# A change to a kernel

A Trainium2 kernel in raw Bass. Each change is traced through the code before it is run; then its result is given, and at the end why.

## The inputs

From the reference program:

~~~python
D_MODEL = 1024
BATCH = 1
SEQ = 256
DEPTH = 1
GRID_W = 64
CTX_LEN = 256
HEAD_DIM = 64
N_Q_HEADS = 8
N_KV_HEADS = 2
Q_PER_KV = N_Q_HEADS // N_KV_HEADS
ATTN_WIDTH = N_Q_HEADS * HEAD_DIM
KV_WIDTH = N_KV_HEADS * HEAD_DIM
WINDOW = 128
BLOCK = 128
ROPE_BASE = 10000.0
ROPE_PAIRS = HEAD_DIM // 4
CONV_WIDTH = D_MODEL // 2
CONV_K = 3
PEER_HEADS = 8
PEER_KEY_DIM = 256
PEER_N_KEYS = 128
PEER_N_EXPERTS = PEER_N_KEYS * PEER_N_KEYS
PEER_TOPK = 16
PEER_CHUNK = 128
N_MOD = 6
EPS = 1e-6
NEG_INF = -1e30
PROJ_SIZES = (ATTN_WIDTH, KV_WIDTH, KV_WIDTH, CONV_WIDTH, CONV_WIDTH, CONV_WIDTH, D_MODEL, D_MODEL)
PROJ_WIDTH = sum(PROJ_SIZES)
PROJ_SPLITS = tuple(int(s) for s in np.cumsum(PROJ_SIZES)[:-1])
KV_START = ATTN_WIDTH
KV_END = ATTN_WIDTH + 2 * KV_WIDTH
DEPTH_2 = 2
N_HEADS = 16
N_KV_HEADS_2 = 4
ROT_DIM = HEAD_DIM // 4
ROPE_THETA = 500000.0
MOBA_BLOCK = 256
MOBA_TOPK = 3
MOBA_QCHUNK = 32
D_FF = 2816
CONV_W = 3
N_A = DEPTH_2 // 2
N_B = DEPTH_2 - N_A
def setup_inputs(seed=0):
    out = dict(first_inputs(seed))
    for name, value in second_inputs(seed + 1).items():
        if name != "x":
            out[name + "_2"] = value
    return out
def setup_inputs(seed=0):
    import zlib
    import numpy as np
    out = dict(_drawn_inputs(seed))
    spreads = {}
    factors = {'attn_sink': 8.0,
     'attn_norm_2': 8.0,
     'kv_norm_2': 8.0,
     'sinks_b_2': 61.225,
     'ffn_norm_2': 4.712,
     'conv_b_2': 8.0,
     'final_norm_2': 8.316}
    for name, (base, spread) in spreads.items():
        noise = np.random.default_rng([zlib.crc32(name.encode()), seed]).standard_normal(out[name].shape)
        drawn = base * np.exp(spread * noise) if base else spread * noise
        out[name] = jnp.asarray(drawn.astype(out[name].dtype))
    for name, factor in factors.items():
        out[name] = (out[name] * factor).astype(out[name].dtype)
    return out
~~~

## The kernel

This version passes the check below. Parts that the changes do not touch are left out, as marked.

~~~python
from contextlib import ExitStack
import numpy as np
import concourse.bass as bass
from concourse import mybir
F32 = mybir.dt.float32
F32R = mybir.dt.float32r
U32 = mybir.dt.uint32
I32 = mybir.dt.int32
ALU = mybir.AluOpType
ACT = mybir.ActivationFunctionType
AX = mybir.AxisListType
P = 128
T = 256
TB = T // P
D = 1024
KT = D // P
# ... lines 17 to 28 left out
DOT_TILES = list(range(2 * KT, 3 * KT)) + list(range(4 * KT, 5 * KT)) + list(range(3 * KT, 4 * KT)) + list(range(5 * KT, 6 * KT))
# ... lines 30 to 38 left out
FF_TILES = D_FF // P
FF_STEPS = FF_TILES // 2
CONV_W = 3
LAYERS = 2
SLOTS = 3
CHUNK = 2048
# ... lines 45 to 57 left out
C_MEAN = C_ONES + P
C_FREQ = C_MEAN + P
C_EPS = C_FREQ + 1
# ... lines 61 to 68 left out
C_END = C_MASK + 10 * P
ALIGN = 8
V_C = 0
V_BMOD = 16
# ... lines 73 to 76 left out
V_KVN = V_CONV1 + CONV_W * CONV_TILES
V_FINAL2 = V_KVN + KT
# ... lines 79 to 82 left out
V_END = V_CONVW + LAYERS * CONV_W * 2 * FF_TILES
# ... lines 84 to 88 left out
        quarter, half = HD // 4, HD // 2
# ... lines 90 to 117 left out
        self.eng, self.sem, self.n = eng, sem, 0
        self.before = 0
# ... lines 120 to 133 left out
def build(nc, a, out):
    ctx = ExitStack()
    with ctx:
        def sb(name, shape, dt=F32):
            return ctx.enter_context(nc.sbuf_tensor(name, shape, dt))
        def sem(name):
            return ctx.enter_context(nc.semaphore(name))
        const = sb("const", [P, C_END])
        vcol = sb("vcol", [P, V_END])
# ... lines 143 to 149 left out
        c_row = sb("c_row", [P, D])[:, :]
# ... lines 151 to 154 left out
        rcol = sb("rcol", [P, TB])[:, :]
# ... lines 156 to 158 left out
        (wlow,) = over(("wlow", [P, SLOTS, CHUNK], F32R))
        wring = sb("wring", [P, SLOTS, CHUNK])
        head_sc, hits = over(("head_sc", [P, TB, PEER_HEADS, 2 * N_KEYS], F32), ("hits", [P, 2, TOPK, TOPK], F32))
        whigh = sb("whigh", [P, SLOTS, CHUNK], F32R)
        g_high, g_low = over(("g_high", [P, FF_TILES, T], F32R), ("g_low", [P, FF_TILES, T], F32R))
# ... lines 164 to 168 left out
        xT = sb("xT", [P, KT, T])
        hT = sb("hT", [P, KT, T])
        cT = sb("cT", [P, KT, T])
        a_high, a_low = over(("a_high", [P, KT, T], F32R), ("a_low", [P, KT, T], F32R))
        tok_a = sb("tok_a", [P, TB, D])
        tok_b = sb("tok_b", [P, TB, D])
# ... lines 175 to 178 left out
        lowered = sb("lowered", [P, 2, TB, 8])
        expsum = sb("expsum", [P, 2, TB, 8])
        sinkexp = sb("sinkexp", [P, 2, TB, 8])
        inverse = sb("inverse", [P, TB, 8])
        tmp = sb("tmp", [P, 2, 2 * T])
        diag = sb("diag", [P, DIAGS, P])
        coef = sb("coef", [P, 4])
# ... lines 186 to 195 left out
        experts = sb("experts", [P, TB, CHOSEN], U32)
        share = sb("share", [P, TB, CHOSEN])
        dots = sb("dots", [P, TB, CHOSEN])
# ... lines 199 to 204 left out
        banks = ctx.enter_context(nc.psum_tensor("banks", [P, 8, 512], F32))
# ... lines 206 to 217 left out
        v2 = arena[:, 2 * KT * T:3 * KT * T].rearrange("p (b n) -> p b n", b=TB)
# ... lines 219 to 225 left out
        ring += [t[:, :, :].rearrange("p b d -> p (b d)") for t in (tok_a, tok_b)]
        keysT = cT[:, :, :].rearrange("p k t -> p (k t)").rearrange("p (h n) -> p h n", n=P)
        mod_sum = spare[:, 0:len(MODS_DVE) * 2 * WIDE].rearrange("p (n s w) -> p n s w", n=len(MODS_DVE), s=2)
        dot_tiles = [region(4, 56 * T), region(4, 60 * T), hT[:, 0:4, :], hT[:, 4:8, :]]
        dot_tiles = [t.rearrange("p k t -> p (k t)") for t in dot_tiles]
        z_high, z_low = c_high[:, 0:4, :], c_low[:, 0:4, :]
        o_high, o_low = c_high[:, 4:8, :], c_low[:, 4:8, :]
        mod_early = [arena[:, i * CHUNK:(i + 1) * CHUNK].rearrange("p (k n) -> p k n", k=KT) for i in range(MODS_EARLY)]
# ... lines 234 to 239 stand in the diff
        averaging = const[:, C_MEAN:C_MEAN + P]
        ident_in, const_in = sem("ident_in"), sem("const_in")
        vec_in, more_in = sem("vec_in"), sem("more_in")
        x_in, ctx_in, keys_in = sem("x_in"), sem("ctx_in"), sem("keys_in")
        landed = [sem(f"landed{s}") for s in range(SLOTS)]
        cond_ready = sem("cond_ready")
        norm_squares, norm_sums, norm_root = sem("norm_squares"), sem("norm_sums"), sem("norm_root")
        gain_ready, ratio_ready = sem("gain_ready"), sem("ratio_ready")
        scale_ready, x_scaled = sem("scale_ready"), sem("x_scaled")
# ... lines 249 to 262 left out
        w_rounded, w_split = sem("w_rounded"), sem("w_split")
# ... lines 264 to 268 left out
        final_ready = sem("final_ready")
# ... lines 270 to 276 left out
        x_part = sem("x_part")
# ... lines 278 to 286 left out
        acc_ready, acc_turned, acc_read = sem("acc_ready"), sem("acc_turned"), sem("acc_read")
        proj2_made, proj2_read = sem("proj2_made"), sem("proj2_read")
        rot2_made, roped2 = sem("rot2_made"), sem("roped2")
        dup2_made, dup2_read = sem("dup2_made"), sem("dup2_read")
        wo_made, wo_read = sem("wo_made"), sem("wo_read")
        gate_made, value_made = sem("gate_made"), sem("value_made")
        gate_begun, value_begun = sem("gate_begun"), sem("value_begun")
# ... lines 294 to 300 stand in the diff
        group_count = [0]
        quad_count = [0, 0]
        finish_count = [0]
        TURN, WEIGH, BACK = 2, 4, 6
        FIRST_SLOT = 10
        def attention_plan(which):
            heads, each = ((HEADS_1, 2), (HEADS_2, 4), (HEADS_2, 4))[which]
# ... lines 308 to 310 left out
            for half in range(heads // 8):
                for qb in range(TB):
# ... lines 313 to 323 left out
            if which == 0:
                plan.update(q=q1, k=lambda h: kdup1[:, h // 4, :], v=v1, vcol=lambda h: (h // 4) * HD, o=o1)
            elif which == 1:
                plan.update(q=q2, k=lambda h: k2[:, h // 2, :], v=v2, vcol=lambda h: h * HD, o=o2)
            else:
                plan.update(q=q2, k=lambda h: kdup2[:, h // 4, :], v=v2, vcol=lambda h: (h // 4) * HD, o=o2)
# ... lines 330 to 346 left out
            else:
                plan["at"] = {FIRST_SLOT + 2 * n: g for n, g in enumerate(groups)}
                plan["slots"] = max(plan["at"]) + BACK + 2
                for slot in range(plan["slots"]):
# ... lines 351 to 398 left out
        for l in range(LAYERS):
# ... lines 400 to 406 left out
            wo_chunks.append([add(chunk_of((a["w_o_a_2"], a["w_o_b_2"])[l], i), (wo_made, 4 * l + i + 1))
                              for i in range(4)])
            first = splits
            up0 = l * 2 * FF_STEPS
            gate = add(chunk_of(a["w_up_2"], up0), (gate_made, l * FF_STEPS + 1))
            value = add(chunk_of(a["w_up_2"], up0 + FF_STEPS), (value_made, l * FF_STEPS + 1))
            slots = [gate["slot"], value["slot"], len_of_ring[0] % SLOTS]
            ffn_plan.append(dict(slots=slots, fills=[fills[slots[0]] - 1, fills[slots[1]] - 1, fills[slots[2]]],
                                 split=first))
            len_of_ring[0] += 2
            fills[slots[0]] += FF_STEPS
            fills[slots[1]] += FF_STEPS - 1
            fills[slots[2]] += FF_STEPS - 1
            splits += 3 * FF_STEPS - 2
# ... lines 421 to 427 left out
        def ffn_split(l, kind, i, last=False):
            base = 2 * ffn_plan[l]["split"]
            if kind == "down":
                return base + 4 + 6 * i + (0 if last else 4)
            return base + (0 if kind == "gate" else 2) + (6 * i - 2 if not isinstance(i, int) or i > 0 else 0)
        block = ctx.enter_context(nc.Block())
        @block.sync
        def _(sp):
            held = [None] * SLOTS
            def load(slot, src, used):
                if held[slot] is not None:
                    sp.wait_ge(*held[slot])
                sp.dma_start(wring[:, slot, :], src).then_inc(landed[slot], 16)
                held[slot] = used
            def load_mod(i):
                sp.dma_start(mod_early[i].rearrange("p k n -> p (k n)"), chunk_of(a["w_mod"], i)).then_inc(mod_in[i], 16)
            for i in range(3):
                load_mod(i)
            sp.dma_start(xT[:, :, :].rearrange("p k t -> p (k t)"), a["x"]).then_inc(x_in, 16)
            load_mod(3)
            sp.dma_start(c_row, a["c_rows"]).then_inc(c_row_in, 16)
            for i in range(4, MODS_EARLY):
                load_mod(i)
            sp.dma_start(cT[:, :, :].rearrange("p k t -> p (k t)"), a["ctx"]).then_inc(ctx_in, 16)
# ... lines 452 to 455 left out
            sp.dma_start(const[:, C_EARLY:], a["const"][:, C_EARLY:]).then_inc(const_in, 16)
            for l in range(LAYERS + 1):
                while at < len(chunks):
                    c = chunks[at]
                    if c is in_chunks[5]:
                        sp.wait_ge(h_ready, normed(1))
                        sp.dma_start(cT[:, :, :].rearrange("p k t -> p (k t)"), a["peer_sub_keys"]).then_inc(keys_in, 16)
                    if c is proj2_chunks[0][0]:
                        sp.wait_ge(row_in[(ROWS - 1) % RING], 16 * ((ROWS - 1) // RING + 1))
                    load(c["slot"], c["src"], c["used"])
                    at += 1
                    if l < LAYERS and c["used"][0] is value_made:
                        break
                if l == LAYERS:
                    break
                f0, slots = l * FF_STEPS, ffn_plan[l]["slots"]
                def ffn_up(i):
                    for s, made in ((0, gate_made), (1, value_made)):
                        cols = a["w_up_2"][bass.ds(i * P + (2 * l + s) * FF_STEPS * P, P), :]
                        load(slots[s], cols, (made, i + (f0 + 1)))
                def ffn_down(i, slot=slots[2]):
                    rows = a["w_down_2"][bass.ds(i * P + l * FF_STEPS * P, P), :]
                    load(slot, rows, (down_made, i + (f0 + 1)))
                ffn_up(1)
                ffn_down(0)
                with sp.Fori(2, FF_STEPS) as i:
                    held[slots[0]], held[slots[1]] = (gate_made, i + f0), (value_made, i + f0)
                    held[slots[2]] = (down_made, i + (f0 - 1))
                    ffn_up(i)
                    ffn_down(i - 1)
                held[slots[0]], held[slots[1]] = (gate_made, f0 + FF_STEPS), (value_made, f0 + FF_STEPS)
# ... lines 487 to 493 stand in the diff
        def _(pe):
            high_low = ((a_high, a_low), (c_high, c_low), (f_high, f_low))
            def passes(dst, w, x, k, first, last, w_moves=False):
                (wh, wl), (xh, xl) = w, x
                for n, (l, r) in enumerate(((wh, xh), (wh, xl), (wl, xh))):
                    if w_moves:
                        l, r = r, l
                    mm = nc.tensor.matmul(dst, l(k), r(k), start=first and n == 0, stop=last and n == 2)
                return mm
            def tile_pair(bank, c, operand, coming=None, only=(0, 1), columns=0):
                for j in only:
                    if columns % 2 == 0:
                        half = j if c["kts"] == KT else columns // 2
                        if j == 0 or c["kts"] == KT:
                            pe.wait_ge(w_split, 2 * c["split"] + half + 1)
                    at = (columns + j) * P
                    wh, wl = (t[:, c["slot"], :].rearrange("p (k n) -> p k n", k=c["kts"])[:, :, at:at + P]
                              for t in (whigh, wlow))
                    for k in range(c["kts"]):
                        if coming is not None and j == only[0] and k % 2 == 0:
                            pe.wait_ge(coming[0], coming[1] + k // 2 + 1)
                        mm = passes(banks[:, bank, j * T:(j + 1) * T],
                                    (lambda k: wh[:, k, :], lambda k: wl[:, k, :]),
# ... lines 517 to 528 left out
            def token_major(dst, c, operand, tb, lo, width):
                for k in range(KT):
                    mm = passes(dst, tuple((lambda k, t=t: t[:, c["slot"], :].rearrange("p (k n) -> p k n", k=KT)
                                            [:, k, lo:lo + width]) for t in (whigh, wlow)),
                                tuple((lambda k, t=t: t[:, k, tb * P:(tb + 1) * P]) for t in operand),
# ... lines 534 to 536 left out
            norms = 0
            def norm_sum(src=hT):
                nonlocal norms
                for k in range(KT):
                    if k % 2 == 0:
                        pe.wait_ge(norm_squares, (norms * KT + k) // 2 + 1)
                    mm = nc.tensor.matmul(norm_bank(norms), averaging, src[:, k, :], start=(k == 0),
                                          stop=(k == KT - 1))
                mm.then_inc(norm_sums, 1)
                norms += 1
            def scale_columns(which):
                pe.wait_ge(scale_ready, which + 1)
                for b in range(TB):
# ... lines 550 to 552 left out
            def mod_turn(p):
                pe.wait_ge(mod_row_read, p + 1)
                for j in range(2):
                    t = 2 * MODS_PE[p] + j
                    mm = nc.tensor.transpose(banks[:, 7, 2 * t:2 * t + 2], mod_row[:, p % 2, j * P:(j + 1) * P],
                                             ident[0:2, 0:2])
# ... lines 559 to 586 left out
            pe.wait_ge(norm_squares, KT)
            norm_sum(ctx_squares)
            def key_value(j, half):
                c = in_chunks[0]
                wh, wl = (t[:, c["slot"], :].rearrange("p (k n) -> p k n", k=KT)[:, :, half * P:(half + 1) * P]
                          for t in (whigh, wlow))
                pe.wait_ge(w_split, 2 * c["split"] + half + 1)
# ... lines 594 to 641 left out
                        mm = nc.tensor.matmul(banks[:, g["bank"], (h % 8) * HD:(h % 8 + 1) * HD],
                                              probsT[:, e % 4, b * P:(b + 1) * P],
                                              plan["v"][:, kb, plan["vcol"](h):plan["vcol"](h) + HD],
                                              start=(kb == 0), stop=(kb == blocks - 1))
# ... lines 646 to 653 left out
            def attention(which):
                plan = plans[which]
                groups = plan["groups"]
                def wo_part(g, half):
# ... lines 658 to 660 left out
                    for j in range(2):
                        pe.wait_ge(w_split, 2 * c["split"] + j + 1)
# ... lines 663 to 684 left out
                for g in range(4):
                    if g == 3:
                        wo_part(3, 0)
                    wo_part(g, 1).then_inc(wo_made, 1)
# ... lines 689 to 763 left out
            def turn_h2(g):
                if g >= 2:
                    pe.wait_ge(h2_read, g - 1)
                for j in range(4):
                    kt = 4 * (g % 2) + j
# ... lines 769 to 785 left out
            def turn_back(b):
# ... lines 787 to 789 left out
                for g in range(2):
                    for j in range(4):
                        kt = 4 * g + j
                        mm = nc.tensor.transpose(banks[:, g, j * P:(j + 1) * P], peer_acc[:, b, kt * P:(kt + 1) * P],
                                                 ident)
                    mm.then_inc(acc_turned, 1)
            for n in range(ROWS):
                b, k = divmod(n, CHOSEN)
                pe.wait_ge(diag_ready, n + 1)
                for half in range(2):
                    mm = nc.tensor.matmul(banks[:, 2 + 2 * b + half, :], diag[:, n % DIAGS, :],
                                          ring[n % RING][:, D + half * 512:D + (half + 1) * 512],
# ... lines 802 to 815 left out
            for l in range(LAYERS):
                pending = []
                def rotate():
# ... lines 819 to 825 left out
                    nc.tensor.matmul(banks[:, 3 + r % 2, :], const[:, C_ROT2:C_ROT2 + P], raw[:, r % 2, :],
                                     start=True, stop=True).then_inc(rot2_made, 1)
                    r += 1
                for (kind, c), chunk in zip(proj2[l], proj2_chunks[l]):
# ... lines 830 to 837 left out
                    if kind == "v":
                        pe.wait_ge(w_split, 2 * chunk["split"] + 2)
                        if c == 0:
                            scale_columns(l)
                        for b in range(TB):
# ... lines 843 to 846 left out
                    if norm is not None and norm != 5:
                        norm_sum()
                        if l == 0:
                            norm_sum(cT)
# ... lines 851 to 855 left out
                if l == 1:
                    pe.wait_ge(roped2, 9)
                    pe.wait_ge(rcol_read, 2)
                    for kv in range(KV_HEADS_2):
                        nc.tensor.matmul(banks[:, 6 + kv // 2, (kv % 2) * T:(kv % 2 + 1) * T],
                                         const[:, C_DUP + (kv % 2) * P:C_DUP + (kv % 2 + 1) * P], k2[:, kv // 2, :],
# ... lines 862 to 866 left out
                slots, f0 = ffn_plan[l]["slots"], l * FF_STEPS
                def ffn_up(i, first=False):
                    for s, made, taken in ((0, gate_made, gate_taken), (1, value_made, value_taken)):
                        if not (first and l == 0):
                            pe.wait_ge(taken, i + f0)
                        for j in range(2):
                            pe.wait_ge(w_split, ffn_split(l, ("gate", "value")[s], i) + (j + 1))
                            wh, wl = (t[:, slots[s], :].rearrange("p (k n) -> p k n", k=KT)[:, :, j * P:(j + 1) * P]
                                      for t in (whigh, wlow))
                            for k in range(KT):
                                if first and s == 0 and j == 0 and k % 2 == 0:
                                    pe.wait_ge(h_ready, normed((3, 6)[l], k + 2))
                                mm = passes(banks[:, 4 + s, j * T:(j + 1) * T],
                                            (lambda k: wh[:, k, :], lambda k: wl[:, k, :]),
                                            (lambda k: f_high[:, k, :], lambda k: f_low[:, k, :]), k, k == 0,
                                            k == KT - 1)
# ... lines 883 to 895 stand in the diff
                                                      w[:, t * P:(t + 1) * P], g,
# ... lines 897 to 925 stand in the diff
            act.dma_start(const[:, 0:C_EARLY], a["const"][:, 0:C_EARLY]).then_inc(ident_in, 16)
            act.dma_start(vcol[:, P:], a["vectors"][:, P:V_END]).then_inc(more_in, 16)
            act.dma_start(sinks, a["vectors"][:, V_END:]).then_inc(more_in, 16)
            act.dma_start(posi, a["positions_2"]).then_inc(more_in, 16)
            def copy(dst, src):
                return nc.scalar.activation(dst, src, ACT.Copy)
            def flat(v):
                return v.rearrange("p k t -> p (k t)")
            def round_weights(slot, kts, landed_value):
# ... lines 935 to 937 left out
                for src, dst in zip(half_views(slot, kts, wring), half_views(slot, kts, whigh)):
# ... lines 939 to 944 left out
            norms = 0
            def square(src, ready, count, step=1, dst=hT):
                nonlocal norms
                if norms >= 1:
                    act.wait_ge(norm_sums, norms)
                for g in range(4):
                    act.wait_ge(ready, count + (g + 1) * step)
                    nc.scalar.activation(dst[:, 2 * g:2 * g + 2, :], src[:, 2 * g:2 * g + 2, :],
                                         ACT.Square).then_inc(norm_squares, 1)
                norms += 1
            def sqrt(norm):
                act.wait_ge(norm_sums, norm + 1)
                nc.scalar.activation(root[:, norm % 2, :], norm_bank(norm), ACT.Sqrt,
                                     bias=const[:, C_EPS:C_EPS + 1]).then_inc(norm_root, 1)
            def square_x(norm):
                square(xT, x_part, 0)
                sqrt(norm)
            def round_gained(part, gain, high):
                for g in range(4):
                    act.wait_ge(x_part, part + g + 1)
                    for k in (2 * g, 2 * g + 1):
                        ins = nc.scalar.activation(high[:, k, :], xT[:, k, :], ACT.Copy, scale=gain[:, k:k + 1])
                    ins.then_inc(h_rounded, 1)
            def columns_out(which):
                act.wait_ge(rcol_made, which + 1)
                copy(rcol, banks[:, 7, 0:TB]).then_inc(rcol_read, 1)
# ... lines 971 to 976 left out
            nc.scalar.activation(csil[:, :, :].rearrange("p k s -> p s k"),
                                 vcol[:, V_C:V_C + 16].rearrange("p (s k) -> p s k", s=2), ACT.Silu).then_inc(cond_ready, 1)
            for p in range(ROWS_1):
                if p == 1:
                    square(xT, x_in, 16, step=0)
# ... lines 982 to 986 left out
                if p == 5:
                    act.wait_ge(mod_rows, 1)
                    square(cT, ctx_in, 16, step=0, dst=ctx_squares)
                rows_out(p)
            round_next()
            def shift(dst, count, group, which, high=None):
                for k in range(KT):
                    act.wait_ge(scaled, count + k + 1)
                    ins = nc.scalar.activation(dst[:, k, :], dst[:, k, :], ACT.Identity,
                                               bias=mod[:, group * KT + k, which:which + 1])
# ... lines 997 to 1004 left out
            shift(hT, 0, 0, 0, a_high)
            round_next()
            sqrt(1)
            shift(cT, KT, 0, 1, c_high)
# ... lines 1009 to 1014 left out
            def exps(g):
                width = g["blocks"] * P
                act.wait_ge(max_ready, g["n"] + 1)
                for j, h in enumerate(g["heads"]):
                    part = scores[:, g["n"] % 2, j * width:(j + 1) * width]
                    nc.scalar.activation(part, part, ACT.Exp, bias=lowered[:, g["half"], g["qb"], h % 8:h % 8 + 1],
                                         accum_out=expsum[:, g["half"], g["qb"], h % 8:h % 8 + 1]
# ... lines 1022 to 1105 left out
            def scores_out(h):
                act.wait_ge(ps_made, h + 1)
                copy(head_sc[:, :, h, :], banks[:, 4 + h % 2, :].rearrange("p (b n) -> p b n", b=TB)).then_inc(ps_read, 1)
# ... lines 1109 to 1127 left out
            def spread(n):
# ... lines 1129 to 1135 left out
                nc.scalar.activation(c, dot, ACT.Copy, scale=share[:, b, k:k + 1]).then_inc(coef_ready, 1)
# ... lines 1137 to 1139 left out
                nc.scalar.activation(diag[:, n % DIAGS, :], ident, ACT.Copy, scale=c).then_inc(diag_ready, 1)
# ... lines 1141 to 1162 left out
            for l in range(LAYERS):
                if l == 0:
# ... lines 1165 to 1168 left out
                    square(xT, x_part, 4)
                    norms += 1
                    for g in range(4):
                        for k in (2 * g, 2 * g + 1):
                            ins = nc.scalar.activation(cT[:, k, :], xT[:, k, :], ACT.Square,
                                                       scale=vcol[:, V_FINAL1 + k:V_FINAL1 + k + 1])
                        ins.then_inc(norm_squares, 1)
# ... lines 1176 to 1178 left out
                    nc.scalar.activation(root[:, 0, :], root[:, 0, :], ACT.Sqrt,
                                         bias=const[:, C_EPS:C_EPS + 1]).then_inc(norm_root, 1)
                else:
                    round_gained(12, vcol[:, V_KVN:V_KVN + KT], f_high)
                    square(xT, x_part, 12)
                    round_gained(12, vcol[:, V_ATTN + KT:V_ATTN + 2 * KT], a_high)
                    sqrt(6)
                    round_next()
                for n, (kind, c) in enumerate(proj2[l]):
# ... lines 1188 to 1191 left out
                    if kind == "v":
                        for b in range(TB):
                            ins = nc.scalar.activation(v2[:, b, c * WIDE:(c + 1) * WIDE],
                                                       banks[:, m % 3, b * WIDE:(b + 1) * WIDE], ACT.Copy,
                                                       scale=rcol[:, b:b + 1])
# ... lines 1197 to 1211 left out
                round_gained(8 + 8 * l, vcol[:, V_FFN + l * KT:V_FFN + (l + 1) * KT], f_high)
                square(xT, x_part, 8 + 8 * l)
                sqrt(5 + 2 * l)
                f0, fill, slots = l * FF_STEPS, ffn_plan[l]["fills"], ffn_plan[l]["slots"]
                bias0 = V_CONVB + l * 2 * FF_TILES
                tap0 = V_CONVW + (l * CONV_W + 2) * 2 * FF_TILES
                def begin(i, s, first):
                    taken, begun = ((gate_taken, gate_begun), (value_taken, value_begun))[s]
                    if not first:
                        act.wait_ge(ff_ready, i + f0)
                        act.sem_inc(act_pass, 1)
                    act.wait_ge(taken, i + (f0 + 1))
                    act.sem_inc(act_pass, 1)
                    for j in range(2):
                        t = i * 2 + (s * FF_TILES + j)
                        ins = nc.scalar.activation(cbuf[:, s, j, :], ubuf[:, s, j, :], ACT.Identity, bias=vcol[:, bass.ds(t + bias0, 1)],
                                                   scale=vcol[:, bass.ds(t + tap0, 1)])
                    ins.then_inc(begun, 1)
                def ffn(i, first=False, last=False):
                    begin(i, 0, first)
                    if not last:
                        round_weights(slots[0], KT, (i + (fill[0] + 2)) * 16)
                    begin(i, 1, first)
                    act.wait_ge(gate_done, i + (f0 + 1))
                    nc.scalar.activation(silu, tmp[:, 0, :], ACT.Silu).then_inc(silu_ready, 1)
                    if not last:
                        round_weights(slots[1], KT, (i + (fill[1] + 2)) * 16)
                    act.wait_ge(g_made, i + (f0 + 1))
                    act.sem_inc(act_pass, 1)
                    copy(g_high[:, bass.ds(i * 2, 2), :], cbuf[:, 1, :, :]).then_inc(g_rounded, 1)
                    if last:
                        round_weights(slots[0], 2, (fill[0] + FF_STEPS + 1) * 16)
                    else:
                        round_weights(slots[2], 2, (i + (fill[2] + 1)) * 16)
                ffn(0, first=(l == 0))
                with act.Fori(1, FF_STEPS - 1) as i:
                    ffn(i)
# ... lines 1249 to 1262 stand in the diff
                if n == 0:
                    pool.wait_ge(mod_rows, ROWS_1)
                if n == 2:
                    pool.wait_ge(h_ready, normed(1, 0))
                if n >= 4:
                    pool.wait_ge(tile_used, n - 3)
                pool.dma_start(dot_tiles[n % 4], a["w_mod_t"][(tile - 2 * KT) * P:(tile - 2 * KT + 1) * P, :]
                               ).then_inc(tile_in[n % 4], 16)
            for n in range(ROWS):
                b, k = divmod(n, CHOSEN)
                if n % TOPK == 0:
                    pool.wait_ge(chosen, n // TOPK + 1)
                if n >= RING:
                    pool.wait_ge(row_used, n - RING + 1)
                nc.gpsimd.indirect_dma_start(
# ... lines 1278 to 1283 stand in the diff
            def flat(v):
                return v.rearrange("p k t -> p (k t)")
            V = nc.vector
            def angles():
                ang, turns = tmp[:, 0, 0:T], tmp[:, 1, 0:T]
                dve.wait_ge(const_in, 16)
                dve.wait_ge(more_in, 48)
                step.link(V.tensor_scalar(sinks, sinks, -1.0, None, ALU.mult))
                step.link(V.tensor_copy(turns, posi))
                step.link(V.tensor_scalar(ang, turns, const[:, C_FREQ:C_FREQ + 1], None, ALU.mult))
                step.link(V.tensor_scalar(turns, ang, float(1 / (2 * np.pi)), None, ALU.mult))
# ... lines 1295 to 1301 left out
                V.tensor_scalar(tmp[:, 0, T:2 * T], turns, -1.0, float(np.pi / 2), ALU.mult, ALU.add).then_inc(angles_ready, 1)
            split_next = iter(to_split)
            def low_weights(slot, kts, count):
                for j, (w, high, low) in enumerate(zip(*(half_views(slot, kts, t) for t in (wring, whigh, wlow)))):
                    dve.wait_ge(w_rounded, count + (j + 1))
                    V.tensor_tensor(low, w, high.bitcast(F32), ALU.subtract).then_inc(w_split, 1)
# ... lines 1308 to 1313 left out
            def norm_inverse(i):
                dve.wait_ge(norm_root, i + 1)
                step.link(V.reciprocal(rstd[:, i % 2, :], root[:, i % 2, :]))
            def scale(dst, src, i, gain, ready, pairs=None, norm=None):
                def low(g):
                    dve.wait_ge(h_rounded, normed(norm, 2 * g + 2))
                    sl = slice(2 * g, 2 * g + 2)
# ... lines 1321 to 1328 left out
            def low_gained(norm, gain, high, low):
                for g in range(4):
                    dve.wait_ge(h_rounded, normed(norm, 2 * g + 2))
                    for k in (2 * g, 2 * g + 1):
                        ins = V.scalar_tensor_tensor(out=low[:, k, :], in0=xT[:, k, :], scalar=gain[:, k:k + 1],
                                                     in1=high[:, k, :].bitcast(F32), op0=ALU.mult, op1=ALU.subtract)
                    ins.then_inc(h_ready, 1)
            def modulation(first, last):
                bias = vcol[:, V_BMOD + first:V_BMOD + last].unsqueeze(2).to_broadcast([P, last - first, 2])
                return V.tensor_tensor(mod[:, first:last, :],
                                       banks[:, 7, 2 * first:2 * last].rearrange("p (t s) -> p t s", s=2), bias, ALU.add)
            def gains(n, group, which, norm):
                return V.scalar_tensor_tensor(out=gain1[:, n, :], in0=mod[:, group * KT:(group + 1) * KT, which],
                                              scalar=1.0, in1=vcol[:, norm:norm + KT], op0=ALU.add, op1=ALU.mult)
# ... lines 1343 to 1374 left out
            scale(hT, xT, 0, gain1[:, 0, :], scaled, (a_high, a_low), 0)
            low_next()
            norm_inverse(1)
            scale(cT, cT, 1, gain1[:, 1, :], scaled, (c_high, c_low), 1)
# ... lines 1379 to 1383 left out
            def dot_tile():
# ... lines 1385 to 1387 left out
                V.tensor_tensor_reduce(out=w, in0=w, in1=c_row, scale=1.0, scalar=0.0, op0=ALU.mult, op1=ALU.add,
                                       accum_out=mod[:, DOT_TILES[n], 0:1]).then_inc(tile_used, 1)
# ... lines 1390 to 1454 left out
                    V.tensor_tensor(sinkexp[:, g["half"], g["qb"], :], lowered[:, g["half"], g["qb"], :],
                                    sinks[:, g["sink0"]:g["sink0"] + 8], ALU.subtract).then_inc(sink_shifted, 1)
# ... lines 1457 to 1549 left out
                        V.tensor_tensor(sinkexp[:, g["half"], g["qb"], :], lowered[:, g["half"], g["qb"], :],
                                        sinks[:, g["sink0"]:g["sink0"] + 8], ALU.subtract).then_inc(sink_shifted, 1)
# ... lines 1552 to 1609 left out
            for g in range(4):
# ... lines 1611 to 1616 left out
                ins.then_inc(x_part, 1)
# ... lines 1618 to 1623 left out
            dve.wait_ge(x_part, 4)
# ... lines 1625 to 1721 left out
            def dot_product(n):
                b, k = divmod(n, CHOSEN)
                dve.wait_ge(row_in[n % RING], 16 * (n // RING + 1))
                V.tensor_tensor_reduce(out=ring[n % RING][:, 0:D], in0=ring[n % RING][:, 0:D], in1=h2tok[:, b, :],
                                       scale=1.0, scalar=0.0, op0=ALU.mult, op1=ALU.add,
                                       accum_out=dots[:, b, k:k + 1]).then_inc(dot_ready, 1)
            def turned_in(b):
                for g in range(2):
                    dve.wait_ge(acc_turned, 2 * b + g + 1)
                    for j in range(4):
# ... lines 1732 to 1736 left out
                        if b == TB - 1 and j % 2:
                            ins.then_inc(x_part, 1)
# ... lines 1739 to 1770 left out
            def both_norms():
                norm_inverse(3)
                step.link(V.tensor_tensor(turn[:, 0, :], rstd[:, 1, :], rstd[:, 1, :], ALU.mult))
                dve.wait_ge(norm_sums, 5)
# ... lines 1775 to 1778 left out
                dve.sem_inc(scale_ready, 1)
            def x_out():
                dve.wait_ge(norm_squares, 20)
                for k in range(KT):
                    ins = V.scalar_tensor_tensor(out=xT[:, k, :], in0=xT[:, k, :],
                                                 scalar=vcol[:, V_FINAL1 + k:V_FINAL1 + k + 1], in1=rstd[:, 1, :],
# ... lines 1785 to 1789 left out
            for l in range(LAYERS):
# ... lines 1791 to 1793 left out
                else:
                    low_gained(4, vcol[:, V_KVN:V_KVN + KT], f_high, f_low)
                    low_gained(5, vcol[:, V_ATTN + KT:V_ATTN + 2 * KT], a_high, a_low)
                    low_next()
                    norm_inverse(6)
                    dve.sem_inc(scale_ready, 1)
# ... lines 1800 to 1819 left out
                for g in range(4):
                    dve.wait_ge(wo_made, 4 * l + g + 1)
                    ins = V.tensor_tensor(flat(xT[:, 2 * g:2 * g + 2, :]), banks[:, g, :],
                                          flat(xT[:, 2 * g:2 * g + 2, :]), ALU.add)
                    ins.then_inc(x_part, 1)
                    if g < 3:
                        low_next()
                low_gained((3, 6)[l], vcol[:, V_FFN + l * KT:V_FFN + (l + 1) * KT], f_high, f_low)
                norm_inverse(5 + 2 * l)
                over_tiles = rstd[:, 1, :].unsqueeze(1).to_broadcast([P, 2, T])
                f0, slots = l * FF_STEPS, ffn_plan[l]["slots"]
                STEP = 4
                def take(i, s):
                    made, taken = ((gate_made, gate_taken), (value_made, value_taken))[s]
                    dve.wait_ge(made, i + (f0 + 1))
                    V.tensor_tensor(ubuf[:, s, :, :], banks[:, 4 + s, :].rearrange("p (j t) -> p j t", j=2), over_tiles,
                                    ALU.mult).then_inc(taken, 1)
                def taps(i, s, count):
                    begun, done = ((gate_begun, gate_done), (value_begun, value_done))[s]
                    dve.wait_ge(begun, i + (f0 + 1))
                    for back in (1, 2):
                        tap0 = V_CONVW + (l * CONV_W + 2 - back) * 2 * FF_TILES + s * FF_TILES
                        for j in range(2):
                            ins = V.scalar_tensor_tensor(
                                out=cbuf[:, s, j, back:T], in0=ubuf[:, s, j, 0:T - back],
                                scalar=vcol[:, bass.ds(i * 2 + (tap0 + j), 1)], in1=cbuf[:, s, j, back:T],
# ... lines 1846 to 1851 left out
                def ffn(i, last=False):
# ... lines 1853 to 1855 left out
                    if not last:
                        low_weights(slots[0], KT, ffn_split(l, "gate", i + 1))
                    take(i, 1)
                    taps(i, 1, count)
                    dve.wait_ge(value_done, i + (f0 + 1))
                    dve.wait_ge(silu_ready, i + (f0 + 1))
                    value = cbuf[:, 1, :, :].rearrange("p j t -> p (j t)")
                    V.tensor_tensor(value, value, silu, ALU.mult).then_inc(g_made, 1)
                    if not last:
                        low_weights(slots[1], KT, ffn_split(l, "value", i + 1))
                    dve.wait_ge(g_rounded, i + (f0 + 1))
                    low_pair(g_low[:, bass.ds(i * 2, 2), :], cbuf[:, 1, :, :],
                             g_high[:, bass.ds(i * 2, 2), :]).then_inc(ff_ready, 1)
                    low_weights(slots[0 if last else 2], 2, ffn_split(l, "down", i, last))
                ffn(0)
                with dve.Fori(1, FF_STEPS - 1) as i:
                    ffn(i)
# ... lines 1873 to 1890 stand in the diff
             v["conv_w_2"]]
    rows, at = [], 0
    for part, end in zip(order, [8, V_BMOD, V_N1, V_N2, V_FINAL1, V_CONV1, V_KVN, V_FINAL2, V_FINAL2 + KT, V_ATTN, V_FFN,
                                 V_CONVB, V_CONVB + LAYERS * 2 * FF_TILES, V_CONVW, V_END]):
        rows.append(np.zeros((end - at, P), np.float32) if part is None else part.reshape(end - at, P))
        at = end
    sinks = np.concatenate([v["attn_sink"][0], v["sinks_b_2"][0]])
    return np.ascontiguousarray(np.concatenate([np.concatenate(rows).T, np.tile(sinks, (P, 1))], axis=1))
def feature_major(x):
    return np.ascontiguousarray(x.reshape(T, KT, P).transpose(2, 1, 0)).reshape(P, KT * T)
# ... lines 1901 to 1904 left out
def column_chunks(w, width):
    w = w.reshape(-1, w.shape[-2] // P, P, w.shape[-1] // width, width)
    return np.ascontiguousarray(w.transpose(0, 3, 2, 1, 4)).reshape(-1, CHUNK)
def row_chunks(w):
    w = w.reshape(-1, 2, P, D)
    return np.ascontiguousarray(w.transpose(0, 2, 1, 3)).reshape(-1, CHUNK)
def kernel(**inputs):
    import concourse.bacc as bacc
    from concourse.bass_utils import run_bass_kernel_spmd as run
    nc = bacc.Bacc("TRN2", target_bir_lowering=False, num_devices=1)
# ... lines 1915 to 1920 stand in the diff
    arrays["peer_sub_keys"] = np.ascontiguousarray(
        inputs["peer_sub_keys"][0].reshape(2 * PEER_HEADS, N_KEYS, P).transpose(2, 0, 1)).reshape(P, 2 * PEER_HEADS * N_KEYS)
    arrays["positions_2"] = np.ascontiguousarray(np.tile(inputs["positions_2"], (P, 1)))
    for name, width in COLUMN_CHUNKS.items():
        arrays[name] = column_chunks(arrays[name], width)
    arrays["w_down_2"] = row_chunks(arrays["w_down_2"])
    arrays["peer_uv"] = np.concatenate([inputs["peer_u"][0], inputs["peer_v"][0]], axis=1)
    aps, feed = {}, {}
    for name, v in arrays.items():
        feed[f"in_{name}"] = v
        aps[name] = nc.dram_tensor(f"in_{name}", v.shape, mybir.dt.from_np(v.dtype), kind="ExternalInput").ap()
    out = nc.dram_tensor("out_x", (1, T, D), F32, kind="ExternalOutput").ap()
# ... lines 1933 to 1935 left out
~~~

## The check

Each version is built for the chip and then run in the instruction-level simulator with its race detector on. The run must end, and the outputs must be finite and agree with the reference within bounds. A version can fail by a data race, a semaphore race, a deadlock, NaN or inf, wrong values, a read of memory that it has not written, or a refusal by the build. The simulator fills memory that was never written with NaN and refuses most reads of bytes that still belong to an earlier tile.

## Change 1, to the kernel above

~~~diff
--- before.py
+++ after.py
@@ -234,6 +234,7 @@
         ctx_squares = region(KT, 0)
         kv_turned = arena[:, 32 * T:34 * T]
         h2tok = scores
+        final_rows, row_squares = tok_b[:, 0, :], tok_b[:, 1, :]
         peer_acc = hT[:, :, :].rearrange("p (b k) t -> p b (k t)", b=TB)
         ident = const[:, C_IDENT:C_IDENT + P]
         ones = const[:, C_ONES:C_ONES + P]
@@ -294,7 +295,10 @@
         gate_done, value_done = sem("gate_done"), sem("value_done")
         silu_ready, ff_ready = sem("silu_ready"), sem("ff_ready")
         down_made = sem("down_made")
-        out_turned, out_read, out_stored = sem("out_turned"), sem("out_read"), sem("out_stored")
+        final_rows_in, x_rows_made = sem("final_rows_in"), sem("x_rows_made")
+        rows_squared, rows_gained = sem("rows_squared"), sem("rows_gained")
+        row_root, row_inverse = sem("row_root"), sem("row_inverse")
+        out_half, out_stored = sem("out_half"), sem("out_stored")
         dve_step, act_pass = sem("dve_step"), sem("act_pass")
         def mask(first, blocks):
             return const[:, C_MASK + first * P:C_MASK + (first + blocks) * P]
@@ -487,7 +491,7 @@
                 held[slots[2]] = (down_made, f0 + FF_STEPS - 1)
                 ffn_down(FF_STEPS - 1, slots[0])
             for b in range(TB):
-                sp.wait_ge(out_read, 2 * (b + 1))
+                sp.wait_ge(out_half, 2 * (b + 1))
                 sp.dma_start(out[0, b * P:(b + 1) * P, :], tok_a[:, b, :]).then_inc(out_stored, 16)
             sp.wait_ge(out_stored, 16 * TB)
         @block.tensor
@@ -883,13 +887,16 @@
                         mm.then_inc(made, 1)
                         if first and s == 0:
                             norm_sum()
+                def down_pair(i, kk, last):
+                    pe.wait_ge(w_split, ffn_split(l, "down", i, last) + (kk + 1))
+                    weights = (t[:, slots[0 if last else 2], :].rearrange("p (k n) -> p k n", k=2)[:, kk, :]
+                               for t in (whigh, wlow))
+                    return tuple(weights), tuple(t[:, bass.ds(i * 2 + kk, 1), :].rearrange("p a t -> p (a t)")
+                                                 for t in (g_high, g_low))
                 def ffn_down(i, first=False, last=False):
                     pe.wait_ge(ff_ready, i + (f0 + 1))
                     for kk in range(2):
-                        pe.wait_ge(w_split, ffn_split(l, "down", i, last) + (kk + 1))
-                        wh, wl = (t[:, slots[0 if last else 2], :].rearrange("p (k n) -> p k n", k=2)[:, kk, :]
-                                  for t in (whigh, wlow))
-                        gh, gl = (t[:, bass.ds(i * 2 + kk, 1), :].rearrange("p a t -> p (a t)") for t in (g_high, g_low))
+                        (wh, wl), (gh, gl) = down_pair(i, kk, last)
                         for t in range(KT):
                             for n, (w, g) in enumerate(((wh, gh), (wh, gl), (wl, gh))):
                                 mm = nc.tensor.matmul(banks[:, t // 2, (t % 2) * T:(t % 2 + 1) * T],
@@ -897,29 +904,47 @@
                                                       start=(first and t % 2 == 0 and kk == 0 and n == 0),
                                                       stop=(last and kk == 1 and n == 2), skip_group_check=True)
                     mm.then_inc(down_made, 1)
+                def x_by_rows():
+                    for b in range(TB):
+                        for k in range(KT):
+                            nc.tensor.matmul(banks[:, 2 * b + k // 4, (k % 4) * P:(k % 4 + 1) * P],
+                                             xT[:, k, b * P:(b + 1) * P], ident, start=(k % 4 == 0), stop=False,
+                                             skip_group_check=True)
+                def down_rows(i, b, kk, last):
+                    (wh, wl), (gh, gl) = down_pair(i, kk, last)
+                    for g, w in ((gh, wh), (gh, wl), (gl, wh)):
+                        for half in range(2):
+                            mm = nc.tensor.matmul(banks[:, 2 * b + half, :], g[:, b * P:(b + 1) * P],
+                                                  w[:, half * 512:(half + 1) * 512], start=False,
+                                                  stop=(last and kk == 1), skip_group_check=True)
+                    return mm
+                def ffn_down_rows(i, last=False):
+                    pe.wait_ge(ff_ready, i + (f0 + 1))
+                    if last:
+                        for b in range(TB):
+                            for kk in range(2):
+                                mm = down_rows(i, b, kk, last)
+                            mm.then_inc(x_rows_made, 1)
+                        return
+                    for kk in range(2):
+                        for b in range(TB):
+                            mm = down_rows(i, b, kk, last)
+                    mm.then_inc(down_made, 1)
                 ffn_up(0, True)
                 ffn_up(1)
-                ffn_down(0, True)
-                with pe.Fori(2, FF_STEPS) as i:
-                    ffn_up(i)
-                    ffn_down(i - 1)
-                ffn_down(FF_STEPS - 1, False, True)
-            def turn_out(g):
-                for j in range(4):
-                    kt = 4 * (g % 2) + j
-                    pe.wait_ge(final_ready, kt + 1)
-                    mm = nc.tensor.transpose(banks[:, g, j * P:(j + 1) * P], cT[:, kt, (g // 2) * P:(g // 2 + 1) * P],
-                                             ident)
-                mm.then_inc(out_turned, 1)
-            turn_out(0)
-            pe.wait_ge(norm_squares, 4 * (norms + 1))
-            for b in range(TB):
-                for k in range(KT):
-                    mm = nc.tensor.matmul(banks[:, 7, b:b + 1], hT[:, k, b * P:(b + 1) * P], averaging[:, 0:1],
-                                          start=(k == 0), stop=(k == KT - 1))
-            mm.then_inc(norm_sums, 1)
-            for g in range(1, 4):
-                turn_out(g)
+                if l == LAYERS - 1:
+                    x_by_rows()
+                    ffn_down_rows(0)
+                    for i in range(2, FF_STEPS):
+                        ffn_up(i)
+                        ffn_down_rows(i - 1)
+                    ffn_down_rows(FF_STEPS - 1, True)
+                else:
+                    ffn_down(0, True)
+                    with pe.Fori(2, FF_STEPS) as i:
+                        ffn_up(i)
+                        ffn_down(i - 1)
+                    ffn_down(FF_STEPS - 1, False, True)
         @block.scalar
         def _(act):
             act.dma_start(vcol[:, 0:P], a["vectors"][:, 0:P]).then_inc(vec_in, 16)
@@ -1249,14 +1274,17 @@
                 ffn(FF_STEPS - 1, last=True)
                 for _ in range(2):
                     round_next()
-            square(xT, x_part, 20)
-            act.wait_ge(norm_sums, 9)
-            nc.scalar.activation(rcol, banks[:, 7, 0:TB], ACT.Sqrt, bias=const[:, C_EPS:C_EPS + 1]).then_inc(norm_root, 1)
-            act.wait_ge(scale_ready, 3)
-            for g in range(4):
-                act.wait_ge(out_turned, g + 1)
-                nc.scalar.activation(tok_a[:, g // 2, (g % 2) * 512:(g % 2 + 1) * 512], banks[:, g, :], ACT.Copy,
-                                     scale=rcol[:, g // 2:g // 2 + 1]).then_inc(out_read, 1)
+            for b in range(TB):
+                act.wait_ge(x_rows_made, b + 1)
+                nc.scalar.activation(row_squares, banks[:, 2 * b:2 * b + 2, :].rearrange("p h n -> p (h n)"), ACT.Square,
+                                     accum_out=rcol[:, b:b + 1]).then_inc(rows_squared, 1)
+                act.wait_ge(rows_squared, b + 1)
+                nc.scalar.activation(rcol[:, b:b + 1], rcol[:, b:b + 1], ACT.Sqrt, bias=const[:, C_EPS:C_EPS + 1],
+                                     scale=1.0 / D).then_inc(row_root, 1)
+                act.wait_ge(row_inverse, b + 1)
+                act.wait_ge(rows_gained, b + 1)
+                nc.scalar.activation(tok_a[:, b, 512:D], tok_a[:, b, 512:D], ACT.Copy,
+                                     scale=rcol[:, b:b + 1]).then_inc(out_half, 1)
         @block.gpsimd
         def _(pool):
             for n, tile in enumerate(DOT_TILES):
@@ -1278,6 +1306,8 @@
                     out=ring[n % RING], out_offset=None, in_=a["peer_uv"],
                     in_offset=bass.IndirectOffsetOnAxis(ap=experts[:, b, k:k + 1], axis=0),
                 ).then_inc(row_in[n % RING], 16)
+            pool.wait_ge(wo_made, 4 * LAYERS)
+            pool.dma_start(final_rows, a["final_rows"]).then_inc(final_rows_in, 16)
         @block.vector
         def _(dve):
             step = Steps(dve, dve_step)
@@ -1873,18 +1903,25 @@
                 ffn(FF_STEPS - 1, last=True)
                 step.n += STEP * FF_STEPS
                 low_next()
+                if l == LAYERS - 1:
+                    break
                 dve.wait_ge(down_made, (l + 1) * FF_STEPS)
                 for g in range(4):
                     ins = V.tensor_tensor(flat(xT[:, 2 * g:2 * g + 2, :]), banks[:, g, :],
                                           flat(xT[:, 2 * g:2 * g + 2, :]), ALU.add)
                     ins.then_inc(x_part, 1)
                 low_next()
-            for k in range(KT):
-                dve.wait_ge(x_part, 20 + k // 2 + 1)
-                V.tensor_scalar(cT[:, k, :], xT[:, k, :], vcol[:, V_FINAL2 + k:V_FINAL2 + k + 1], None, ALU.mult
-                                ).then_inc(final_ready, 1)
-            dve.wait_ge(norm_root, 9)
-            V.reciprocal(rcol, rcol).then_inc(scale_ready, 1)
+            dve.wait_ge(final_rows_in, 16)
+            for b in range(TB):
+                dve.wait_ge(x_rows_made, b + 1)
+                V.tensor_tensor(tok_a[:, b, :], banks[:, 2 * b:2 * b + 2, :].rearrange("p h n -> p (h n)"), final_rows,
+                                ALU.mult).then_inc(rows_gained, 1)
+                dve.wait_ge(row_root, b + 1)
+                V.reciprocal(rcol[:, b:b + 1], rcol[:, b:b + 1]).then_inc(row_inverse, 1)
+                dve.wait_ge(rows_gained, b + 1)
+                dve.wait_ge(row_inverse, b + 1)
+                V.tensor_scalar(tok_a[:, b, 0:512], tok_a[:, b, 0:512], rcol[:, b:b + 1], None, ALU.mult
+                                ).then_inc(out_half, 1)
 def vectors(v):
     order = [v["c"][0], v["c_ctx"], v["b_mod"][0], v["norm1_g"][0], v["norm2_g"][0], v["final_g"], v["conv_w"][0],
              v["kv_norm_2"], v["final_norm_2"], None, v["attn_norm_2"], v["ffn_norm_2"], v["conv_b_2"], None,
@@ -1915,6 +1952,7 @@
     arrays = {name: np.ascontiguousarray(inputs[name]) for name in NAMES}
     arrays["w_mod_t"] = np.ascontiguousarray(inputs["w_mod"][0][:, 2 * D:].T)
     arrays["c_rows"] = np.ascontiguousarray(np.tile(inputs["c"], (P, 1)))
+    arrays["final_rows"] = np.ascontiguousarray(np.tile(inputs["final_norm_2"].reshape(1, D), (P, 1)))
     arrays["const"] = shape_constants()
     arrays["vectors"] = vectors(inputs)
     arrays["x"], arrays["ctx"] = feature_major(inputs["x"][0]), feature_major(inputs["ctx"][0])
~~~

### Trace

1. The hunks, in order.
- `final_rows, row_squares = tok_b[:, 0, :], tok_b[:, 1, :]`: two new views of `tok_b`, which is also a gather ring entry.
- Semaphores: `out_turned`, `out_read` go; `final_rows_in`, `x_rows_made`, `rows_squared`, `rows_gained`, `row_root`, `row_inverse`, `out_half` come.
- SP: the store waits on `out_half` at 2 and 4.
- PE: `down_pair` is factored out; `x_by_rows`, `down_rows`, `ffn_down_rows` write banks 0 to 3 token-major for layer 1; the layer 1 loop is unrolled; the final transposes and norm sum go.
- ACT: the tail squares rows from banks 2b, 2b+1, takes the root in `rcol`, scales the upper half of `tok_a`.
- Pool: a DMA into `final_rows` after `wo_made` reaches 8.
- DVE: layer 1 breaks before its residual add; a new tail reads banks 2b, 2b+1 into `tok_a`.
- Host: `final_rows`, [128, 1024].

2. Accumulation start. Does `start=(k % 4 == 0)` lose part of x? For b=0, k=0 starts bank 0, columns 0:128; k=1,2,3 write columns 128:512 with `start=False`, where the bits are now clear, so they overwrite. k=4 starts bank 1. For b=1 banks 2 and 3 follow. The Trainium skill's PSUM page gives the whole bank as the zero region, and no other group is open there. Later `down_rows` matmuls add on set bits. Each element receives x plus all down products.

3. Shapes. `xT[:, k, b*P:(b+1)*P]` as stationary with `ident` gives [token, feature] in columns `k % 4`. `g[:, b*P:(b+1)*P]` is [128 ff, 128 tokens], `w[:, half*512:...]` is [128 ff, 512 features]; the output is exactly one bank. High-high, high-low and low-high are all present through `(gh, wh), (gh, wl), (gl, wh)`. No mismatch.

4. Are banks 0 to 3 and `xT` settled when `x_by_rows` runs? It follows `ffn_up(0, True)`, which waits for `h_ready` at `normed(6, k + 2)`. DVE raises that in `low_gained`, after `h_rounded`, which ACT raises after `x_part`, raised by the adds that read banks 0 to 3 and write `xT`. The chain covers all four groups.

5. Counts of `down_made`. Unrolled trips i=2, a middle trip i=6 and i=10 (FF_STEPS is 11) call `ffn_down_rows(1)`, `(5)`, `(9)`; the first call is 0. That is ten increments, so layer 1 ends at 21. The highest SP wait in layer 1 for slot 2 is `(down_made, i + (f0 - 1))` at i=10, value 20. The last load goes to `slots[0]` and waits on `gate_made`. The DVE wait at 22 is skipped by the `break`. No printed waiter is stranded, and `ffn_split` takes integer i with the same formula.

6. Does the last pass release the readers properly? For `last`, b=0 runs kk=0,1 and raises `x_rows_made` to 1 with banks 0 and 1 complete; b=1 then writes banks 2 and 3. PE matmuls complete in program order. The PE writes of b=1 are in other banks than the reads of b=0, so that overlap is clean.

7. `final_rows`. The Pool wait at `wo_made` 8 is after the PE's ring reads in PE order. DVE waits `final_rows_in` 16 before reading. Whether another buffer of the FFN aliases `tok_b` stands in left-out lines; nothing printed does so. `row_squares` is written by ACT only and never read.

8. `rcol`. ACT writes the sum, waits `rows_squared`, takes the root with `scale=1.0 / D` and eps, raises `row_root`; DVE waits, inverts, raises `row_inverse`; ACT waits before using it. DVE also waits for its own `row_inverse`. Mean square plus eps, root, reciprocal: the right norm.

9. `out_half` has two incrementers. Can SP's 2 be met by two increments of one engine? ACT's second needs `rows_gained` 2, from a DVE instruction behind DVE's first `out_half`. DVE's second needs `row_root` 2, from an ACT instruction behind ACT's first. Both queues are strict FIFO, so both first halves precede any second one. This closes.

10. PSUM reads in the tail. After `act.wait_ge(x_rows_made, b + 1)` ACT runs `Square` over `banks[:, 2 * b:2 * b + 2, :]`. After `dve.wait_ge(x_rows_made, b + 1)` DVE runs `V.tensor_tensor(tok_a[:, b, :], banks[:, 2 * b:2 * b + 2, :]..., final_rows, ...)`. Does anything separate them? `rows_squared` is waited on by ACT alone. `rows_gained` is waited on by ACT only after its `Sqrt`. DVE waits `row_root` only after its multiply was issued. At b=0 both are released by the same value 1; `final_rows` was asked for a whole FFN earlier, so it does not delay DVE. Each instruction covers 1024 elements on 128 partitions in banks 0 and 1 from the same start.

11. Does it matter that both only read? The Trainium skill's PSUM page says that a ScalarE read and a VectorE read of one bank and quadrant at once raise a collision, with wrong reader data. Bytes do not race, since neither writes; a bank conflict remains. The removed tail had ACT alone reading each of these banks. At b=1 the same pair meets on banks 2 and 3, gated only by value 2.

12. Forecast. Arithmetic, counts, lifetimes and the shared semaphore hold. The unordered pair of ACT and DVE reads of banks 0 and 1 is the one fault found, present on the ordinary schedule. Whether the detector reports two reads is the main uncertainty; a bank conflict is the expected first failure.

Verdict before the run: it fails with a data race (chance of passing: 45 in 100).

### Result

The version failed with a data race.

~~~text
PsumBankConflict: PSUM bank conflict (core 0): Activation READ(banks) and the earlier DVE READ(banks) both use PSUM bank 0, partitions 0-31, and nothing orders them: the earlier instruction is DVE instruction #2027 and engine Activation is only synchronized with DVE instructions through #2026.
Prior Instruction I-13888 : DVE TensorTensor wait:S[x_rows_made]>=1 out=[dt.float32@tok_a_set:[[2048, 128], [1, 1024]]] in=[dt.float32@banks_set:[[4096, 128], [1, 1024]], dt.float32@tok_b_set:[[2048, 128], [1, 1024]]] op=AluOpType.mult  update:S[rows_gained]++1
Current Instruction I-9835 : ACT Activation wait:S[x_rows_made]>=1 out=[dt.float32@tok_b_set+1024:[[2048, 128], [1, 1024]], dt.float32@rcol_set:[[2, 128], [1, 1]]] in=[dt.float32@banks_set:[[4096, 128], [1, 1024]], 0, 1, 0] func=ActivationFunctionType.Square  update:S[rows_squared]++1
~~~

## Trying a fix

Step 10 found this: ACT I-9835, the `Square`, and DVE I-13888, the multiply, both read bank 0 after `x_rows_made` 1, and ACT is synchronized only through DVE #2026, one short of #2027. DVE should wait for `rows_squared` before multiplying, at both values of `b`.

~~~diff
--- before.py
+++ after.py
@@ -1915,4 +1915,5 @@
             for b in range(TB):
                 dve.wait_ge(x_rows_made, b + 1)
+                dve.wait_ge(rows_squared, b + 1)
                 V.tensor_tensor(tok_a[:, b, :], banks[:, 2 * b:2 * b + 2, :].rearrange("p h n -> p (h n)"), final_rows,
                                 ALU.mult).then_inc(rows_gained, 1)
~~~

Each multiply now follows the `Square` of its own two banks; the next `Square` uses the other pair. No cycle arises, because `Square` of block b needs from DVE only `row_inverse` and `rows_gained` at b. Counts stay: `rows_squared` reaches 2 from ACT alone. What remains is a later fault hidden behind the first, for instance on `out_half` or `tok_b`, or in the values. Chance of passing: 85 in 100.

The patched version passed the check.

The pass confirms that waiting for `rows_squared` closes the reported conflict, that both values of `b` hold, and that the risks named for `out_half`, `tok_b` and the values did not show in the check; the patched version was not run on a chip. The patch cures the fault and keeps the token-major tail. It gives up the overlap of `Square` and the multiply within one block. On the question of a cycle: `Square` of block 1 stands behind ACT's waits for `row_inverse` and `rows_gained` at count 1, which DVE raises in block 0, so the added wait closes none.

## Why change 1 failed

The rule comes from the message and the Trainium skill's PSUM page: two engines may not access one bank and quadrant at once, reads included. Before the change, ACT alone read each of these banks in the tail, after `out_turned`.

A run on a chip would go wrong if the reads overlap, which the common release makes likely (not run): the same page measured ScalarE read against VectorE read as raising `PSUM_COLLISION`, with mostly wrong data for the readers.

The trace in hindsight. Steps 10 and 11 decided it, and they hold. The result settles the doubt in step 12 whether the detector reports two reads; it does.

Recounted: ten `down_made` increments in layer 1 bring 21, and the last SP wait is 20, as step 5 says; the `out_half` argument of step 9 holds, also with the added wait in the patched version.

FF_STEPS is 11 from `D_FF` 2816, 22 tiles, halved. Step 7 left the aliasing of `tok_b` to left-out lines, and step 4 took the order of `normed` values from a helper that is not printed. The patched version's pass shows no second fault at either place.

To carry over. When a change lets two engines access the same PSUM bank and quadrant, even if both only read, look for a wait that orders the two accesses; a shared producer semaphore releases both and orders neither against the other.
